# A change to a kernel

A Trainium2 kernel in Tile. Each change is traced through the code before it is run; then its result is given, and at the end why.

## The inputs

From the reference program:

~~~python
D_MODEL = 1024
BATCH = 1
SEQ = 256
DEPTH = 2
GRID_W = 64
CTX_LEN = 256
EPS = 1e-6
GLA_HEADS = 4
GLA_DK = 64
GLA_DV = 128
GLA_GATE_RANK = 16
GLA_GATE_NORM = 16.0
GLA_CHUNK = 64
MLA_HEADS = 4
MLA_NOPE = 128
MLA_ROPE = 64
MLA_V = 128
MLA_Q_RANK = 256
MLA_KV_RANK = 128
MLA_SCALE = (MLA_NOPE + MLA_ROPE) ** -0.5
ROPE_BASE = 10000.0
Q_BLOCK = 128
GLA_QK_W = GLA_HEADS * GLA_DK
GLA_V_W = GLA_HEADS * GLA_DV
MLA_V_W = MLA_HEADS * MLA_V
D_MIX = GLA_V_W + MLA_V_W
IN_PARTS = (('gla_q', GLA_QK_W), ('gla_k', GLA_QK_W), ('gla_v', GLA_V_W),
            ('gla_gf', GLA_GATE_RANK), ('gla_gb', GLA_GATE_RANK), ('gla_r', GLA_V_W),
            ('mla_cq', MLA_Q_RANK), ('mla_ckv', MLA_KV_RANK), ('mla_kr', MLA_ROPE))
D_IN = sum(w for _, w in IN_PARTS)
ALL_PARTS = tuple(n for n, _ in IN_PARTS)
CTX_STATE_PARTS = ('gla_k', 'gla_v', 'gla_gf', 'gla_gb', 'mla_ckv', 'mla_kr')
D_FF_DENSE = 2816
N_EXPERTS = 8
TOP_K = 2
D_FF_EXPERT = 3584
N_MOE = DEPTH // 2
def setup_inputs(seed: int = 0) -> dict:
    key = jax.random.key(seed)
    ks = iter(jax.random.split(key, 32))
    nrm = lambda shape, scale: jax.random.normal(next(ks), shape, jnp.float32) * scale
    gain = lambda shape: 1.0 + 0.02 * jax.random.normal(next(ks), shape, jnp.float32)
    D = D_MODEL
    return {
        'x': nrm((BATCH, SEQ, D), 1.0),
        'c': nrm((BATCH, D), 1.0),
        'ctx': nrm((BATCH, CTX_LEN, D), 1.0),
        'c_ctx': nrm((D,), 1.0),
        'w_mod': nrm((DEPTH, D, 6 * D), 0.5 * D ** -0.5),
        'b_mod': nrm((DEPTH, 6 * D), 0.02),
        'ln1_g': gain((DEPTH, D)),
        'ln2_g': gain((DEPTH, D)),
        'w_in': nrm((DEPTH, D, D_IN), D ** -0.5),
        'w_gla_g2': nrm((DEPTH, 2, GLA_GATE_RANK, GLA_QK_W), GLA_GATE_RANK ** -0.5),
        'b_gla_g2': nrm((DEPTH, 2, GLA_QK_W), 0.1),
        'gla_norm_g': gain((DEPTH, GLA_DV)),
        'mla_q_norm_g': gain((DEPTH, MLA_Q_RANK)),
        'w_uq': nrm((DEPTH, MLA_Q_RANK, MLA_HEADS * (MLA_NOPE + MLA_ROPE)), MLA_Q_RANK ** -0.5),
        'mla_kv_norm_g': gain((DEPTH, MLA_KV_RANK)),
        'w_ukv': nrm((DEPTH, MLA_KV_RANK, MLA_HEADS * (MLA_NOPE + MLA_V)), MLA_KV_RANK ** -0.5),
        'w_out': nrm((DEPTH, D_MIX, D), D_MIX ** -0.5),
        'ffn_w_gate': nrm((N_DENSE, D, D_FF_DENSE), D ** -0.5),
        'ffn_w_up': nrm((N_DENSE, D, D_FF_DENSE), D ** -0.5),
        'ffn_w_down': nrm((N_DENSE, D_FF_DENSE, D), D_FF_DENSE ** -0.5),
        'router_w': nrm((N_MOE, D, N_EXPERTS), D ** -0.5),
        'exp_w_gate': nrm((N_MOE, N_EXPERTS, D, D_FF_EXPERT), D ** -0.5),
        'exp_w_up': nrm((N_MOE, N_EXPERTS, D, D_FF_EXPERT), D ** -0.5),
        'exp_w_down': nrm((N_MOE, N_EXPERTS, D_FF_EXPERT, D), D_FF_EXPERT ** -0.5),
        'final_norm_g': gain((D,)),
    }
def setup_inputs(seed=0):
    import zlib
    import numpy as np
    out = dict(_drawn_inputs(seed))
    spreads = {}
    factors = {'ln1_g': 4.993,
     'ln2_g': 4.263,
     'b_gla_g2': 4.007,
     'gla_norm_g': 6.498,
     'mla_q_norm_g': 8.0,
     'mla_kv_norm_g': 8.0,
     'final_norm_g': 2.855}
    for name, (base, spread) in spreads.items():
        noise = np.random.default_rng([zlib.crc32(name.encode()), seed]).standard_normal(out[name].shape)
        drawn = base * np.exp(spread * noise) if base else spread * noise
        out[name] = jnp.asarray(drawn.astype(out[name].dtype))
    for name, factor in factors.items():
        out[name] = (out[name] * factor).astype(out[name].dtype)
    return out
~~~

## The kernel

This version passes the check below. Parts that the changes do not touch are left out, as marked.

~~~python
from contextlib import ExitStack
import numpy as np
import concourse.bass as bass
import concourse.tile as tile
from concourse import mybir
from concourse._compat import with_exitstack
F32 = mybir.dt.float32
F32R = mybir.dt.float32r
U8 = mybir.dt.uint8
U32 = mybir.dt.uint32
I32 = mybir.dt.int32
AF = mybir.ActivationFunctionType
ALU = mybir.AluOpType
AX = mybir.AxisListType
PSUM = bass.MemoryType.PSUM
P = 128
KD = 8
EPS = 1e-6
BS = [64, 32, 16, 8, 4, 2, 1]
NLEV = len(BS)
SCALE = 192.0 ** -0.5
FT0 = 22
PARTS = [(0, 8), (8, 8), (16, 6)]
NE = 8
NCH = 7
LOGEXP = "natural_log_exp_and_others"
(C_O32, C_ID, C_BC, C_ONE, C_S32, C_M256, C_M128, C_PERM, C_DUP, C_DUPS, C_COS, C_SIN, C_END) = (
    0, 32, 160, 672, 800, 832, 864, 896, 1024, 1152, 1280, 1536, 1792)
M_TRI, M_IOTA, M_FOLD, M_SLOT, M_END = 0, 128, 488, 496, 500
NS, MORE = 96, 1
V_BM, V_LN1, V_LN2, V_FIN, V_GLA, V_QN, V_KVN, V_C, V_END = 0, 96, 112, 128, 136, 138, 142, 144, 160
G_TM, G_KM, G_MK, G_END = 0, 1920, 2176, 2560
Q_W, K_W, E_W = 64 * NLEV, 64 * (NLEV - 1), 960
@with_exitstack
def backbone(ctx: ExitStack, tc: tile.TileContext, io, out, dbg=None, upto="all"):
    nc = tc.nc
    dbg = dbg or {}
    def dump(name, ap):
        if name in dbg:
            nc.sync.dma_start(dbg[name], ap)
    def pool(stack, name, bufs=1, **kw):
        return stack.enter_context(tc.tile_pool(name=name, bufs=bufs, reuse_waits="tile", **kw))
# ... lines 43 to 47 left out
    def bank(name, tag="pj"):
        return ps.tile([P, 512], F32, tag=tag, name=name, bufs=2)
    def log_exp_set():
        tc.keep_in_program_order(nc.scalar.preload_act_table_set(LOGEXP))
    log_exp_set()
    vec = cst.tile([P, V_END], F32, name="vec")
    nc.sync.dma_start(vec, io["vecs"])
    cf = cst.tile([P, C_END], F32, name="cf")
    nc.sync.dma_start(cf[:, :C_ID], io["cst"][:, :C_ID])
    ident = cf[:, C_ID:C_ID + P]
    one = cst.tile([P, 1], F32, name="one")
    nc.vector.memset(one, 1.0)
    eps = cst.tile([P, 1], F32, name="eps")
    nc.vector.memset(eps, EPS)
    def x_tile(name):
        return xp.tile([P, KD, 512], F32, tag="x", name=name)
    modT = [cst.tile([P, 48, 2], F32, name=f"modT{i}") for i in range(2)]
    lnneg = cst.tile([P, 40], F32, name="lnneg")
    nc.vector.tensor_scalar(lnneg, vec[:, V_LN1:V_GLA], -0.5, None, op0=ALU.mult)
    gneg = cst.tile([P, 8], F32, name="gneg")
    nc.vector.tensor_scalar(gneg, vec[:, V_GLA:V_C], -0.5, None, op0=ALU.mult)
    cs = cst.tile([P, KD, 38], F32, name="cs")
    nc.gpsimd.memset(cs, 0.0)
    sg = cst.tile([P, 16], F32, name="sg")
    def log_sigmoid(o, x):
        nc.scalar.activation(o, x, AF.Abs)
        nc.scalar.activation(o, o, AF.Exp, scale=-1.0)
        nc.scalar.activation(o, o, AF.Ln, bias=one)
        nc.vector.scalar_tensor_tensor(o, x, 0.0, o, op0=ALU.min, op1=ALU.subtract)
    cvec = vec[:, V_C:V_END]
    log_sigmoid(sg, cvec)
    nc.scalar.activation(sg, sg, AF.Exp)
    nc.vector.tensor_mul(cs[:, :, 6:8], cvec.rearrange("p (v k) -> p k v", v=2), sg.rearrange("p (v k) -> p k v", v=2))
    def mm3(o, ah, al, bh, bl, first, last):
        nc.tensor.matmul(o, ah, bh, start=first, stop=False)
        nc.tensor.matmul(o, ah, bl, start=False, stop=False)
        pe_last[:] = [nc.tensor.matmul(o, al, bh, start=False, stop=last).ins]
    def split(src, hi, lo, eng=None):
        nc.scalar.activation(hi, src, AF.Copy)
        (eng or nc.vector).tensor_sub(lo, src, hi.bitcast(F32))
    def rstd_of(ms, n, tp, tag, preload=False):
        ln = tp.tile([P, n], F32, tag="n1", name=f"ln_{tag}", bufs=1)
        if preload:
            log_exp_set()
        ins = nc.scalar.activation(ln, ms, AF.Ln, bias=eps)
        if preload:
            tc.keep_in_program_order(ins)
        y = tp.tile([P, n], F32, tag="n2", name=f"y_{tag}", bufs=1)
        moe_in["exp"] = nc.scalar.activation(y, ln, AF.Exp, scale=-0.5).ins
        a = tp.tile([P, n], F32, tag="n1", name=f"a_{tag}", bufs=1)
        nc.vector.scalar_tensor_tensor(a, ms, EPS, y, op0=ALU.add, op1=ALU.mult)
        nc.vector.tensor_mul(a, a, y)
        r = tp.tile([P, n], F32, tag="n3", name=f"r_{tag}", bufs=1)
        nc.vector.scalar_tensor_tensor(r, a, -3.0, y, op0=ALU.add, op1=ALU.mult)
        return r
    def token_sums(sq, nt, n, col, tag):
        q = n // 4
        st_ = bank(f"st_{tag}", "t0")[:, :q]
        for k in range(nt):
            s = sq(k)
            for j in range(4):
                nc.tensor.matmul(st_[32 * j:32 * j + 32], cf[:, col:col + 32], s[:, q * j:q * j + q],
                                 start=k == 0, stop=k == nt - 1)
        return st_
    def token_rs(st_, tp, tag, preload=False):
        q = st_.shape[1]
        rq = rstd_of(st_, q, tp, tag, preload)
        bc = bank(f"ms_{tag}", "t0")[:, :4 * q]
        for j in range(4):
            nc.tensor.matmul(bc[:, q * j:q * j + q], cf[:, C_BC + P * j:C_BC + P * j + P], rq, start=True, stop=True)
        return bc
    def x_sums(xT, tag, sq):
        def square(k):
            s = sq(k)
            if k % 2:
                nc.scalar.activation(s, xT[:, k], AF.Square)
            else:
                nc.vector.tensor_mul(s, xT[:, k], xT[:, k])
            return s
        return token_sums(square, KD, 512, C_O32, tag)
    def x_rs(st_, r, tp, tag, preload=False):
        nc.scalar.activation(r, token_rs(st_, tp, tag, preload), AF.Copy)
        return r
    def scales(layer, which, later=False):
        a = cst.tile([P, 8, 2], F32, tag="A", name=f"A{layer}{which}", bufs=2)
# ... lines 133 to 135 left out
        def fill_in(h):
            nc.vector.scalar_tensor_tensor(a[:, h], m[:, o + 8 + h.start:o + 8 + h.stop, :], 1.0,
                                           ln[:, h, None].to_broadcast([P, 4, 2]), op0=ALU.add, op1=ALU.mult)
# ... lines 139 to 143 left out
    def hl_tiles(name):
        hi = [hm.tile([P, 4, 512], F32R, tag="hi", name=f"{name}hi{i}", bufs=2) for i in range(2)]
        lo = [hm.tile([P, 4, 512], F32R, tag="lo", name=f"{name}lo{i}", bufs=2) for i in range(2)]
        def at(tiles):
            get = lambda k: tiles[k // 4][:, k % 4]
            get.whole = tiles
            return get
        return at(hi), at(lo)
    def modulated(xT, n, rs, a, b, hi, lo, tp, tag, ks=range(KD)):
        for k in ks:
            f = tp.tile([P, 512], F32, tag="f", name=f"f_{tag}{k}", bufs=5)
            ws = [slice(256 * s, 256 * s + 256) for s in range(n // 256)]
            if k % 2:
                nc.gpsimd.tensor_mul(f[:, :n], xT[:, k, :n], rs)
                for s, w in enumerate(ws):
                    nc.scalar.activation(f[:, w], f[:, w], AF.Identity, bias=b[:, k, s:s + 1], scale=a[:, k, s:s + 1])
                split(f[:, :n], hi(k)[:, :n], lo(k)[:, :n])
                continue
            for s, w in enumerate(ws):
                nc.vector.scalar_tensor_tensor(f[:, w], xT[:, k, w], a[:, k, s:s + 1], rs[:, w],
                                               op0=ALU.mult, op1=ALU.mult)
                nc.scalar.activation(hi(k)[:, w], f[:, w], AF.Identity, bias=b[:, k, s:s + 1])
                nc.vector.scalar_tensor_tensor(lo(k)[:, w], f[:, w], b[:, k, s:s + 1], hi(k)[:, w].bitcast(F32),
                                               op0=ALU.add, op1=ALU.subtract)
# ... lines 168 to 172 left out
    stream = pool(pre, "stream")
    def raw_tile(shape, name):
        return stream.tile(shape, F32, tag="raw", name=name, bufs=2)
    def w_split(src, n, name, eng=None, shape=None):
        hi = stream.tile([P, KD, P], F32R, tag="whi", name=f"{name}h", bufs=2)[:, :n]
        lo = stream.tile([P, KD, P], F32R, tag="wlo", name=f"{name}l", bufs=2)[:, :n]
        if shape:
            hi, lo = (v.rearrange("p (j k) c -> p j k c", **shape) for v in (hi, lo))
        split(src, hi, lo, eng)
        return hi, lo
    def mod_turn(m, chunks):
        layer, c = chunks[0]
        pm = stream.tile([P, 512], F32, tag="pm", name=f"pm{layer}_{c}", bufs=1)
        nc.scalar.activation(pm, m, AF.Copy)
        for s in range(4):
            pe_last[:] = [nc.tensor.transpose(m[:, s * P:(s + 1) * P], pm[:, s * P:(s + 1) * P], ident).ins]
        n = 2 * len(chunks)
        red = stream.tile([P, 4, 8], F32, tag="red", name=f"red{layer}_{c}", bufs=1)[:, :, :n]
        nc.vector.tensor_reduce(red, m.rearrange("p (s j r) -> p s r j", s=4, j=4)[:, :, :n, :], axis=AX.X, op=ALU.add)
        for i, (layer, c) in enumerate(chunks):
            bm = vec[:, V_BM + 48 * layer + 4 * c:V_BM + 48 * layer + 4 * c + 4]
            nc.vector.tensor_add(modT[layer][:, 4 * c:4 * c + 4, :], red[:, :, 2 * i:2 * i + 2],
                                 bm[:, :, None].to_broadcast([P, 4, 2]))
    def mod_group(chunks, src=None, tag="pj"):
        m = bank(f"mod{chunks[0][0]}_{chunks[0][1]}", tag)
        big = src is not None
        for i, (layer, c) in enumerate(chunks):
            at = 6 - 2 * i
            for h in range(2 if big else 4):
                n = 4 if big else 2
                raw = (src or stream).tile([P, n, 512], F32, tag="rm", name=f"rm{layer}_{c}_{h}", bufs=None if big else 2)
                w = io["w_mod"][layer, c]
                if big:
                    nc.sync.dma_start(raw.rearrange("p (h j) f -> p h j f", h=2),
                                      w[2 * h:2 * h + 2].rearrange("h p j f -> p h j f"))
                else:
                    nc.sync.dma_start(raw, w[h])
                for j in range(n):
                    k = n * h + j
                    g = k % 4
                    ins = nc.tensor.matmul(m[32 * g:32 * g + 32, :], cs[:, k, at:at + 32], raw[:, j, :],
                                           start=i == 0 and k < 4, stop=i == len(chunks) - 1 and k >= 4)
            pe_last[:] = [ins.ins]
            yield
        mod_turn(m, chunks)
        yield
    def mod_chunks(layer, groups, src=None):
        for g in groups:
            yield from mod_group([(layer, c) for c in g], src)
    def drain(steps):
        for _ in steps:
            pass
    xT = x_tile("x0")
    for h in range(2):
        nc.sync.dma_start(xT[:, 4 * h:4 * h + 4], io["xT"][:, 4 * h:4 * h + 4])
    nc.sync.dma_start(cf[:, C_ID:C_ONE], io["cst"][:, C_ID:C_ONE])
    rs0 = glc.tile([P, 512], F32, tag="tmr", name="rs0", bufs=1)
    boot = ExitStack()
    start = boot.enter_context(tc.tile_pool(name="start", bufs=6, side=SIDE_R, reuse_waits="tile"))
    x_rs(x_sums(xT, "l0", lambda k: start.tile([P, 512], F32, tag="sq", name=f"sq0{k}", bufs=2)), rs0, start, "l0")
    drain(mod_group([(0, 0), (0, 2)], start, "t2"))
    w_first = []
    def load_first(i):
        w_first.append(raw_tile([P, 2, KD, P], f"rw0_{2 * i}"))
        nc.sync.dma_start(w_first[i], io["w_in"][0, i].rearrange("p (j k c) -> p j k c", j=2, c=P))
    load_first(0)
    tmr = glc.tile([P, 2, E_W], F32R, tag="tmr", name="tmr", bufs=1)
    kmr = glc.tile([P, 2, P], F32R, name="kmr")
    mask = glc.tile([P, 6, 64], U8, name="mask")
    def gla_constants(tp):
        raw = tp.tile([P, G_KM], F32, tag="gcr", name="gcr", bufs=1)
        nc.sync.dma_start(raw, io["gcst"][:, G_TM:G_KM])
        nc.gpsimd.tensor_copy(tmr.rearrange("p a b -> p (a b)"), raw)
        raw = tp.tile([P, G_KM], F32, tag="gcr", name="gcr2", bufs=1)[:, :G_END - G_KM]
        nc.sync.dma_start(raw, io["gcst"][:, G_KM:])
        nc.gpsimd.tensor_copy(kmr.rearrange("p a b -> p (a b)"), raw[:, :G_MK - G_KM])
        nc.gpsimd.tensor_copy(mask.rearrange("p a b -> p (a b)"), raw[:, G_MK - G_KM:])
    def layer_mix(layer, xT, x_src, fill, end, begun=None):
        ctx_on = layer == 0
        NQ = 512 if ctx_on else 256
        with ExitStack() as ll:
            tmp = pool(ll, f"tmp{layer}")
            short = ll.enter_context(ExitStack())
            act = pool(short, f"act{layer}")
            w2 = act.tile([P, 512], F32, tag="w2", name="w2", bufs=1)
            nc.sync.dma_start(w2[64:97], io["w2"][:, layer])
            kc = act.tile([P, 512], F32, tag="kc", name="kc", bufs=1)
            cq = act.tile([P, 2, 512], F32, name="cq")
            ckv = act.tile([P, 512], F32, name="ckv")
# ... lines 262 to 266 left out
                def cut(p_, i):
                    hi, lo = w_split(w_first[p_][:, :, 4 * i:4 * i + 4], KD, f"w0_{p_}{i}", shape=dict(j=2))
                    return [(hi[:, j], lo[:, j]) for j in range(2)]
                def part(w, ts_, i, js):
                    for j in js:
                        k = 4 * i + j
                        for t in ts_:
                            hi, lo = w[t % 2 if len(w) == 2 else t]
                            mm3(oo[t], hi[:, j, :], lo[:, j, :], hhi(k), hlo(k), k == 0, k == KD - 1)
                def ordered(f, *args):
                    with tc.issue_after(pe_last[0]):
                        f(*args)
# ... lines 279 to 296 left out
                def rest():
                    part(w, range(4), 1, range(4))
                    yield from oo
# ... lines 300 to 360 left out
            if layer == 0:
                nc.sync.dma_start(cf[:, C_ONE:], io["cst"][:, C_ONE:])
                with tc.tile_pool(name="gcr", bufs=1, reuse_waits="tile") as gcr:
# ... lines 364 to 370 left out
            with ExitStack() as gl:
                g1p = pool(gl, f"gla{layer}")
                *gates, cross = gla_states(layer, g1p, tmp, kq, vt, kc, w2)
                go = g1p.tile([P, 4, NQ], F32, name=f"go{layer}")
                def latents(i):
                    o = proj(9 + i if i else 5, NQ if i else 512)
                    if i:
                        nc.scalar.activation(cq[:, i - 1, :NQ], o, AF.Copy)
                    else:
                        nc.scalar.activation(ckv, o, AF.Copy)
                        norm_kv()
                    if i == 2:
                        norm_q()
                def sq_of(src, n, tag):
                    s = tmp.tile([P, n], F32, tag="sq", name=f"sq_{tag}", bufs=2)
                    nc.scalar.activation(s, src, AF.Square)
                    return s
                def norm_kv():
                    st_ = token_sums(lambda k: sq_of(ckv, 512, f"ck{layer}"), 1, 512, C_M128, f"ck{layer}")
                    r = token_rs(st_, tmp, f"ck{layer}")
                    nc.vector.scalar_tensor_tensor(ckv, ckv, gneg[:, 6 + layer:7 + layer], r, op0=ALU.mult, op1=ALU.mult)
                def norm_q():
                    st_ = token_sums(lambda k: sq_of(cq[:, k, :NQ], NQ, f"cq{layer}{k}"), 2, NQ, C_M256, f"cq{layer}")
                    r = token_rs(st_, tmp, f"cq{layer}")
                    for k in range(2):
                        g = gneg[:, 2 + 2 * layer + k:3 + 2 * layer + k]
                        nc.vector.scalar_tensor_tensor(cq[:, k, :NQ], cq[:, k, :NQ], g, r, op0=ALU.mult, op1=ALU.mult)
                def out_gate(h):
                    o = proj(12 + h, NQ)
                    s = tmp.tile([P, NQ], F32, tag="f", name=f"sr{layer}_{h}", bufs=2)
                    log_sigmoid(s, o)
                    nc.scalar.activation(s, s, AF.Exp)
                    nc.vector.tensor_mul(go[:, h, :], o, s)
# ... lines 404 to 428 left out
            for t in range(KD):
                w_t = io["w_out"][layer, t // 2]
                if t < 2:
                    raw = stream.tile([P, 1, KD, P], F32, tag="rm", name=f"ro{layer}_{t}", bufs=2)
                    nc.sync.dma_start(raw, w_t[:, t:t + 1])
                elif t % 2 == 0:
# ... lines 435 to 438 left out
                    elif t == 4:
                        raw = glc.tile([P, 2, KD, P], F32, tag="tmr", name=f"ro{layer}_{t}", bufs=1)
# ... lines 441 to 459 left out
    def mla_queries(layer, NQ, m1, tmp, act, kc, cq):
# ... lines 461 to 465 left out
        def rope(dst, sw, tag):
            t = tmp.tile([P, 512], F32, tag="f", name=f"rp{layer}{tag}", bufs=2)[:, :256]
            nc.vector.tensor_mul(t, sw, sinT)
            nc.vector.tensor_mul(dst, dst, cosT)
            nc.vector.tensor_add(dst, dst, t)
        def whole(name):
            return tmp.tile([P, 512], F32, tag="f", name=f"{name}{layer}", bufs=2)
# ... lines 473 to 493 left out
        def queries(h):
            qn = m1.tile([P, 512], F32, tag="eq", name=f"qn{h}", bufs=2)[:, :NQ]
            o = bank(f"qn{layer}_{h}")[:, :NQ]
            for k in range(2):
                nc.tensor.matmul(o, wuq[:, k, 128 * h:128 * h + 128], cq[:, k, :NQ], start=k == 0, stop=k == 1)
            nc.scalar.activation(qn, o, AF.Copy)
            qa = m1.tile([P, 2, 512], F32R, tag="kz", name=f"qa{h}", bufs=2)[:, :, :NQ]
            o = bank(f"qa{layer}_{h}")[:, :NQ]
            nc.tensor.matmul(o, wukv[:, 0, h], qn, start=True, stop=True)
            split(o, qa[:, 0], qa[:, 1])
            return qa[:, 0], qa[:, 1]
        return kr, qr, queries, wukv
    def hi_lo(tp, hi_tag, lo_tag, n, name, lo_tp=None):
        return tuple(p_.tile([P, 512], F32R, tag=g, name=f"{name}_{g}", bufs=1)[:, :n]
                     for p_, g in ((tp, hi_tag), (lo_tp or tp, lo_tag)))
    def mla(layer, NQ, m1, tmp, ckv, mhi, mlo, kr, qr, queries, wukv):
# ... lines 510 to 519 left out
        for h in range(4):
# ... lines 521 to 524 left out
            u = tmp.tile([P, 512], F32, tag="sq", name=f"u{layer}_{h}", bufs=2)[:, :NQ]
            for grp in range(2 if ctx_on else 1):
                k0 = 0 if grp == 0 else 2
                nk = 4 - k0
                pth = m1.tile([P, 4, 256], F32R, tag="ek", name=f"pth{layer}_{h}{grp}", bufs=2)
                ptl = m1.tile([P, 4, 256], F32R, tag="qz", name=f"ptl{layer}_{h}{grp}", bufs=2)
                for qi in range(2):
# ... lines 532 to 537 left out
                    mx = tmp.tile([P, 4], F32, tag="mx", name=f"mx{layer}_{h}{q}", bufs=3)
                    nc.vector.reduce_max(mx[:, 0:1], s, axis=AX.X)
                    nc.vector.tensor_scalar(mx[:, 1:2], mx[:, 0:1], -SCALE, None, op0=ALU.mult)
                    pr = tmp.tile([P, 512], F32, tag="f", name=f"pr{layer}_{h}{q}", bufs=2)[:, :nk * P]
# ... lines 542 to 557 left out
    def gla_states(layer, g1, tmp, kq, vt, kc, w2):
        ctx_on = layer == 0
        ghi, glo = {}, {}
        for t in (2, 3, 0, 1):
            ghi[t] = g1.tile([P, 512], F32R, tag=f"gh{t}", name=f"ghi{t}", bufs=1)
            glo[t] = g1.tile([P, 512], F32R, tag=f"gl{t}", name=f"glo{t}", bufs=1)
        pst = g1.tile([P, 4, 2, 2, P], F32, name="pst")
        dps = bank(f"dps{layer}", "t2")
        for t in (2, 3, 0, 1):
# ... lines 567 to 569 left out
            a = tmp.tile([P, 512], F32, tag="sq", name=f"ga{layer}_{t}", bufs=2)
# ... lines 571 to 579 left out
            kt = tmp.tile([P, 512], F32, tag="f", name=f"kt{layer}_{t}", bufs=2)
# ... lines 581 to 595 left out
        dsum = tmp.tile([P, 512], F32, tag="sq", name=f"ds{layer}", bufs=2)
# ... lines 597 to 600 left out
        dec = g1.tile([P, 4, 4], F32, name="dec")
        nc.scalar.activation(dec, dtr.rearrange("p (c t r) -> p c t r", c=4, t=4)[:, :, :, 0], AF.Exp)
        S = {(3, 0): pst[:, 2, :, 0], (2, 1): pst[:, 3, :, 1]}
        for d, t, frm in ((0, 0, 3), (1, 1, 2), (0, 1, 0), (1, 0, 1)):
            src = S[frm, d]
            S[t, d] = dst = g1.tile([P, 2, P], F32, name=f"S{t}{d}")
# ... lines 607 to 609 left out
        cross = [g1.tile([P, P], F32, name=f"cross{hh}") for hh in range(2)]
# ... lines 611 to 613 left out
    def gla_tile(layer, t, g1, tmp, kq, vt, S, ghi, glo, cross):
        ts_ = slice(t * P, t * P + P)
        o = bank(f"o{layer}_{t}", "t2")
        ss = g1.tile([P, 4], F32, tag="ss", name=f"ss{layer}_{t}", bufs=2)
        for p_ in range(2):
            tag = f"{layer}_{t}{p_}"
            q, k = kq[:, 1, p_, ts_], kq[:, 0, p_, ts_]
            eq = g1.tile([P, 2, Q_W], F32, tag="eq", name=f"eq{tag}", bufs=2)
            ek = g1.tile([P, 2, 512], F32, tag="ek", name=f"ek{tag}", bufs=2)
            qz = g1.tile([P, 8, P], F32, tag="qz", name=f"qz{tag}", bufs=2)
            kz = g1.tile([P, 8, P], F32, tag="kz", name=f"kz{tag}", bufs=2)
# ... lines 625 to 641 left out
            for hh in range(2):
# ... lines 643 to 646 left out
                for slot, lv in enumerate((7, 0, 1, 2, 3, 4, 5, 6)):
                    ks = k if lv > 5 else kz[:, lv]
                    for i in range(2):
                        nc.tensor.matmul(w[halves[i], slot], ks[r, halves[i]], qz[r, lv, halves[1 - i if lv == 0 else i]],
                                         start=True, stop=True)
                at = g1.tile([P, 64], F32, tag="at", name=f"at{tag}{hh}", bufs=4)
                nc.scalar.activation(at, w[:, 0], AF.Copy)
                for i in range(2):
                    nc.scalar.activation(cross[hh][halves[i], halves[1 - i]], w[halves[i], 1], AF.Copy)
                for lv in range(1, NLEV):
                    nc.vector.copy_predicated(at, mask[:, lv - 1], w[:, lv + 1])
                oo = o[:, h * P:h * P + P]
                first = True
                for d in range(2):
                    if (t, d) in S:
# ... lines 662 to 664 left out
                for i in range(2):
                    nc.tensor.matmul(oo[halves[i]], at[halves[i]], vt[halves[i], t, h * P:h * P + P], start=False, stop=True)
                junk = tmp.tile([P, P], F32, tag="jk", name=f"jk{tag}{hh}", bufs=1)
                nc.scalar.activation(junk, oo, AF.Square, scale=128.0 ** -0.5, accum_out=ss[:, h:h + 1])
        rs = rstd_of(ss, 4, g1, f"o{layer}_{t}")
        on = tmp.tile([P, 512], F32, tag="sq", name=f"on{layer}_{t}", bufs=2)
        nc.vector.tensor_mul(on.rearrange("p (h v) -> p h v", h=4), o.rearrange("p (h v) -> p h v", h=4),
                             rs[:, :, None].to_broadcast([P, 4, P]))
        def done(go, mhi, mlo):
            tr = bank(f"tr{layer}_{t}", "t2")
            for h in range(4):
                nc.tensor.transpose(tr[:, h * P:h * P + P], on[:, h * P:h * P + P], ident)
            g = go[:, :, ts_]
            nc.vector.scalar_tensor_tensor(g, tr.rearrange("p (h t) -> p h t", h=4), gneg[:, layer:layer + 1], g,
                                           op0=ALU.mult, op1=ALU.mult)
            split(g, mhi.whole[0][:, :, ts_], mlo.whole[0][:, :, ts_], nc.gpsimd)
        return done
    def ffn(xT):
        with ExitStack() as ll:
            fm = ll.enter_context(tc.tile_pool(name="fm", bufs=4, reuse_waits="tile"))
            a2, sh2, g2 = scales(0, 1)
            hhi, hlo = hl_tiles("f")
            with ExitStack() as nl:
                md = pool(nl, "mdf", side=SIDE_R)
                st_ = x_sums(xT, "f", lambda k: md.tile([P, 512], F32, tag="sq", name=f"sqf{k}", bufs=8))
                rs = x_rs(st_, md.tile([P, 512], F32, name="rsf"), md, "f")
                modulated(xT, 512, rs, a2, sh2, hhi, hlo, md, "f")
            fp = pool(ll, "ffn")
            tmp = pool(ll, "ftmp")
            drain(mod_group([(0, 10), (0, 11), (1, 0), (1, 1)], fm))
            steps = mod_chunks(1, ((2, 3, 4, 5), (6, 7, 10, 11)), fm)
            for k0, nk in PARTS:
                ghi = fp.tile([P, KD, 512], F32R, tag="ghi", name=f"ghi{k0}")
                glo = fp.tile([P, KD, 512], F32R, tag="glo", name=f"glo{k0}")
                for t in range(nk):
                    raw = raw_tile([P, 2, KD, P], f"rg{k0 + t}")
                    nc.sync.dma_start(raw, io["w_gu"][k0 + t])
                    oo = []
                    for i in range(2):
                        hi, lo = w_split(raw[:, i], KD, f"g{k0 + t}{i}")
                        o = bank(f"gu{k0 + t}{i}", f"t{i}")
# ... lines 706 to 708 left out
                    s = tmp.tile([P, 512], F32, tag="f", name=f"sg{k0 + t}", bufs=2)
# ... lines 710 to 712 left out
                    next(steps, None)
                for t in range(KD):
                    if t % 2 == 0:
                        raw = raw_tile([P, 2, KD, P], f"rd{k0}_{t}")
                        nc.sync.dma_start(raw[:, :, :nk], io["w_d"][t // 2][:, :, k0:k0 + nk])
                    hi, lo = w_split(raw[:, t % 2, :nk], nk, f"d{k0}_{t}")
                    y = bank(f"yd{k0}_{t}", "t2")
                    for k in range(nk):
                        mm3(y, hi[:, k, :], lo[:, k, :], ghi[:, k, :], glo[:, k, :], k == 0, k == nk - 1)
                    for s in range(2):
                        w = slice(256 * s, 256 * s + 256)
                        nc.vector.scalar_tensor_tensor(xT[:, t, w], y[:, w], g2[:, t, s:s + 1], xT[:, t, w],
                                                       op0=ALU.mult, op1=ALU.add)
            sq = [hm.tile([P, 4, 512], F32, tag="lo", name=f"sq1{i}", bufs=2) for i in range(2)]
            log_exp_set()
            rs = x_rs(x_sums(xT, "l1", lambda k: sq[k // 4][:, k % 4]), glc.tile([P, 512], F32, name="rs1"), tmp, "l1")
            drain(mod_group([(1, 8), (1, 9)], fm, "t1"))
        dump("x1", xT)
        return rs
    def open_moe():
        a2, sh2, g2 = scales(1, 1)
        tok = pool(right, "tok", side=SIDE_R)
        raws = right.enter_context(ExitStack())
        mraw.extend((raws.enter_context(tc.tile_pool(name="mraw", bufs=8, side=SIDE_R, reuse_waits="tile")), raws))
        x = tok.tile([P, 2, 1024], F32, name="xtok")
        mc = tok.tile([P, M_END], F32, name="mc")
        nc.sync.dma_start(mc, io["mcst"])
        wr = tok.tile([P, KD, 32], F32, name="wr")
        nc.sync.dma_start(wr, io["w_r"])
        wsh = tok.tile([P, KD, NE], F32, name="wsh")
        nc.vector.tensor_mul(wsh, wr[:, :, :NE], sh2[:, :, 0:1].to_broadcast([P, KD, NE]))
        csum = tok.tile([P, NE], F32, name="csum")
        nc.vector.tensor_reduce(csum, wsh.rearrange("p k e -> p e k"), axis=AX.X, op=ALU.add)
        nc.vector.tensor_mul(wr, wr, a2[:, :, 0:1].to_broadcast([P, KD, 32]))
        lc = bank("lc", "t2")
        nc.tensor.matmul(lc[:, :NE], cf[:, C_ONE:C_ONE + P], csum, start=True, stop=True)
        lconst = tok.tile([P, NE], F32, name="lconst")
        nc.vector.tensor_copy(lconst, lc[:, :NE])
        lg = bank("lg", "t2")
        ss = tok.tile([P, 2, 5], F32, name="ss")
        moe_in.update(x=x, mc=mc, lg=lg, lconst=lconst, ss=ss, a2=a2, sh2=sh2, g2=g2)
        tb = {}
        def squares(part, src):
            junk = bank(f"junk{part}", "t2").rearrange("p (t c) -> p t c", t=2)
            for t in range(2):
                nc.scalar.activation(junk[:, t, :src.shape[2]], src[:, t], AF.Square, scale=1.0 / 32,
                                     accum_out=ss[:, t, part:part + 1])
        def each(xT, k):
            j = k % 4
            nc.tensor.matmul(lg[32 * j:32 * j + 32, :256], wr[:, k, :], xT[:, k, :256], start=k < 4, stop=k >= 4)
            solo = k >= 6
            kk = 0 if solo else k % 2
            if not kk:
                tb[0] = bank(f"tb{k}", f"t{(k if solo else k // 2) % 2}")
            o = tb[0].rearrange("p (t c) -> p t c", t=2)
            for t in range(2):
                nc.tensor.transpose(o[:, t, kk * P:kk * P + P], xT[:, k, t * P:t * P + P], ident)
            if solo or kk:
                k0 = k - kk
                w = slice(k0 * P, k * P + P)
                if solo:
                    squares(k - 3, o[:, :, :P])
                    nc.vector.tensor_copy(x[:, :, w], o[:, :, :P])
                else:
                    nc.scalar.activation(x[:, :, w], o, AF.Copy)
                    squares(k // 2, x[:, :, w])
        return each
    def moe(xT):
        mr = mraw[0]
        with ExitStack() as ll:
# ... lines 783 to 786 left out
            def token_rstd(i, s, tag, **kw):
                ms = tmp.tile([P, 2], F32, tag="ms", name=f"ms_{tag}", bufs=2)[:, :i]
                nc.vector.tensor_reduce(ms, s, axis=AX.X, op=ALU.add)
                return rstd_of(ms, i, tmp, tag, **kw)
            rs = token_rstd(2, ss, "m")
            rooted = moe_in["exp"]
            lgq = mp.tile([P, 256], F32, name="lgq")
# ... lines 794 to 797 left out
            lgs = mp.tile([P, 2, 8], F32, name="lgs")
# ... lines 799 to 802 left out
            tx = xp.tile([P, 2, 2, 1024], F32R, tag="x", name="tx")
# ... lines 804 to 806 left out
            mx = mp.tile([P, 2, 8], F32, name="mx")
            ix = mp.tile([P, 2, 8], U32, name="ix")
# ... lines 809 to 811 left out
            fx = mp.tile([P, 2, 2], F32, name="fx")
            nc.vector.tensor_copy(fx, ix[:, :, 0:2])
            oh = mp.tile([P, 2, 2, 8], F32, name="oh")
            nc.vector.tensor_tensor(oh, mc[:, None, None, M_IOTA:M_IOTA + 8].to_broadcast([P, 2, 2, 8]),
                                    fx[:, :, :, None].to_broadcast([P, 2, 2, 8]), op=ALU.is_equal)
            msel = mp.tile([P, 2, 8], F32, name="msel")
# ... lines 818 to 822 left out
            pos = mp.tile([P, 2, 8], F32, name="pos")
# ... lines 824 to 839 left out
            def load(src, name, home=None):
                if home is None:
                    home = free[rot[0] % len(free)]
                    rot[0] += 1
                tp, tag, bufs = home
                raw = tp.tile([P, 2048], F32, tag=tag, name=name, bufs=bufs)
                nc.sync.dma_start(raw, src)
                return raw
            def zeroed(shape, name, tp, dt=F32, **kw):
                z = tp.tile(shape, dt, name=name, **kw)
                (nc.vector if tp is ps else nc.gpsimd).memset(z.bitcast(F32), 0.0)
                return z
            G, U = (bank(n) for n in "GU")
            T, Tt = (bank(n, "t0") for n in ("T", "Tt"))
            Y, Y3 = (bank(n, "t1") for n in ("Y", "Y3"))
            back = zp.tile([P, 4, 256], F32R, name="back")
            yf = zeroed([P, 2, 512], "yf", zp)
            yhi, ylo = (zp.tile([P, 2, 512], F32R, name=n) for n in ("yhi", "ylo"))
            def select(e):
                sel = xsp.tile([P, 2, 2, NS], F32R, tag="sel", name=f"sel{e}", bufs=2)
                for i in range(2):
                    for t in range(2):
                        nc.vector.tensor_scalar(sel[:, t, i, :], iota, pos[:, t, e + i:e + i + 1], None, op0=ALU.is_equal)
                return sel
            def gather_pair(e, xs):
                sel = select(e)
                for k in range(KD):
                    o = bank(f"gx{e}_{k}", "t2")[:, :2 * NS]
                    for i, src in enumerate((thi, tlo)):
                        for t in range(2):
                            nc.tensor.matmul(o, src[:, t, k * P:k * P + P], sel[:, t].rearrange("p i s -> p (i s)"),
                                             start=i + t == 0, stop=i + t == 2)
                    nc.scalar.activation(xs[:, k].rearrange("p i s -> p (i s)"), o, AF.Identity, bias=sh2[:, k, 0:1],
                                         scale=a2[:, k, 0:1])
            def tokens_of(e):
                return xsp.tile([P, KD, 2, NS], F32, tag="xs", name=f"xs{e}", bufs=2)
            wts = mp.tile([P, 4, 2], F32, name="wts")
            comb = mp.tile([P, 2, 8], F32, name="comb")
            def weigh():
                nc.vector.tensor_sub(wts[:, 0], mx[:, :, 1], mx[:, :, 0])
                nc.scalar.activation(wts[:, 0], wts[:, 0], AF.Exp)
                nc.vector.tensor_scalar(wts[:, 1], wts[:, 0], 1.0, None, op0=ALU.add)
                nc.vector.reciprocal(wts[:, 2], wts[:, 1])
                nc.vector.tensor_mul(wts[:, 3], wts[:, 0], wts[:, 2])
                for t in range(2):
                    nc.vector.tensor_scalar(comb[:, t, :], oh[:, t, 0, :], wts[:, 2, t:t + 1], None, op0=ALU.mult)
                    nc.vector.scalar_tensor_tensor(comb[:, t, :], oh[:, t, 1, :], wts[:, 3, t:t + 1], comb[:, t, :],
                                                   op0=ALU.mult, op1=ALU.add)
            head = {}
            def weights_of(e, at, homes=(None, None)):
                return [head.pop((e, n, at), None) or load(io[n][e, at], f"{n}{e}_{at}", h)
                        for n, h in zip(("w_eg", "w_eu"), homes)]
            def early(e, at, homes=(None, None)):
                head.update({(e, n, at): r for n, r in zip(("w_eg", "w_eu"), weights_of(e, at, homes))})
# ... lines 894 to 902 left out
            cmax = mp.tile([P, 1], F32, name="cmax")
            nc.vector.reduce_max(cmax, count[:, :NE], axis=AX.X)
            cint = mp.tile([P, 1], I32, name="cint")
            nc.vector.tensor_copy(cint, cmax)
            over = mp.tile([P, NE], F32, name="over")
            nc.vector.tensor_scalar(over, count[:, :NE], 64.5, None, op0=ALU.is_gt)
            oint = mp.tile([P, NE], I32, name="oint")
            nc.vector.tensor_copy(oint, over)
            large = [nc.values_load(oint[0:1, e:e + 1], min_val=0, max_val=1) for e in range(NE)]
            where = zp.tile([P, NE, 256], F32, name="where")
            g2row, g2rest = (mp.tile([P, 512 // (1 + i)], F32, name=f"g2row{i}") for i in range(2))
            def lay_out():
# ... lines 915 to 920 left out
                for part, (n, dst) in enumerate(((2, g2row), (4, g2rest))):
                    o = bank(f"g2r{part}", "t2")
                    m = P // n
                    for k in range(KD):
                        dg = mp.tile([P, P], F32, tag="dg", name=f"dg{part}{k}", bufs=2)
# ... lines 926 to 930 left out
            def send_back(e):
                for q in range(4):
                    nc.vector.tensor_scalar(back[:, q], where[:, e], mc[:, M_SLOT + q:M_SLOT + q + 1], None,
                                            op0=ALU.is_equal)
            def outcome(big):
                for dh in range(2):
                    rows, rest = slice(64 * dh, 64 * dh + 64), slice(64 - 64 * dh, 128 - 64 * dh)
                    nc.vector.tensor_mul(yf[rows, dh], Y[rows], g2row[rows])
                    if big:
                        for v in range(2):
                            r = slice(rest.start + 32 * v, rest.start + 32 * v + 32)
                            nc.vector.tensor_mul(yf[r, dh, 256 * v:256 * v + 256], Y3[r, :256], g2rest[r])
                    else:
                        nc.gpsimd.memset(yf[rest, dh], 0.0)
                split(yf, yhi, ylo)
            def scatter(e):
                for dh in range(2):
                    for t in range(2):
                        o = bank(f"sc{e}_{dh}{t}", "t2")
                        for q in range(2):
                            w = slice(256 * q, 256 * q + 256)
                            for n, v in enumerate((yhi, ylo)):
                                nc.tensor.matmul(o[:, w], back[:, 2 * dh + q, t * P:t * P + P], v[:, dh, w],
                                                 start=n == 0, stop=n == 1)
                        w = slice(512 * dh, 512 * dh + 512)
                        nc.vector.scalar_tensor_tensor(x[:, t, w], o, comb[:, t, e:e + 1], x[:, t, w],
                                                       op0=ALU.mult, op1=ALU.add)
            def width(p):
                return 512 if p < 3 else 256
            def gate_up(e, p, xs, kt, raws, main, rest, step):
                i, N, nk = e % 2, width(p), 2 if p < 3 else 4
                raws = [r.rearrange("p (k h f) -> p k h f", k=nk, h=2) for r in raws]
# ... lines 963 to 978 left out
            def gated(e, p, big):
                N = width(p)
                s = mp.tile([P, 512], F32, tag="s", name=f"s{e}{p}{big}", bufs=2)[:, :N]
                tc.keep_in_program_order(nc.scalar.activation(s, G[:, :N], AF.Silu))
                nc.vector.tensor_mul(s, U[:, :N], s)
                s3 = None
                if big:
                    s3 = mp.tile([P, 512], F32, tag="s3", name=f"s3{e}{p}", bufs=2)[:, :N]
                    nc.scalar.activation(s3, T[:, :N], AF.Copy)
                return s, s3
            def turn(e, p, hid, big):
                N = width(p)
# ... lines 991 to 994 left out
                ht = mp.tile([P, 512], F32, tag="ht", name=f"ht{e}{p}{big}", bufs=2)[:, :N]
                nc.scalar.activation(ht, tr, AF.Copy)
                h3 = None
                if big:
# ... lines 999 to 1001 left out
                    h3 = mp.tile([P, 4, 2, 32], F32, tag="h3", name=f"h3{e}{p}", bufs=2)[:, :N // P]
                    sg3 = mp.tile([P, 4, 2, 32], F32, tag="sg3", name=f"sg3{e}{p}", bufs=1)[:, :N // P]
# ... lines 1004 to 1047 left out
            def soon(e):
                return tc.switch_hint({mybir.EngineType.PE: large[e]}, 2, f"size{e}")
# ... lines 1050 to 1085 left out
            lnrow = hm.tile([P, 1024], F32, tag="hi", name="lnrow", bufs=2)
# ... lines 1087 to 1092 left out
            fs = mp.tile([P, 2, 2], F32, name="fs")
            for n in range(2):
                for t in range(2):
                    junk = mp.tile([P, 512], F32, tag="sg", name=f"junk{n}{t}", bufs=2)
                    nc.scalar.activation(junk, x[:, t, 512 * n:512 * n + 512], AF.Square, scale=1.0 / 32,
                                         accum_out=fs[:, t, n:n + 1])
            res = hm.tile([P, 2, 1024], F32, tag="lo", name="res", bufs=2)
# ... lines 1100 to 1119 left out
    spill = dram.tile([P, KD, 256], F32, name="spill")
# ... lines 1121 to 1128 left out
def overflow(tc, nc, first, v):
    mc, pos, comb, x, thi, tlo, io, mr = (v[n] for n in ("mc", "pos", "comb", "x", "thi", "tlo", "io", "mr"))
    a2, sh2, g2, ident, ones, bank, mm3, split = (
        v[n] for n in ("a2", "sh2", "g2", "ident", "ones", "ps_bank", "mm3", "split"))
    one_up = M_IOTA + 1 + first
    with tc.tile_pool(name=f"ov{first}", bufs=1, reuse_waits="tile") as op, tc.For_i(0, NE, 1) as ev:
        pc = op.tile([P, 4], F32, name="pc")
# ... lines 1136 to 1138 left out
        sel = op.tile([P, 2, P], F32R, name="ovsel")
        sel_t = op.tile([P, 256], F32R, name="ovselT")
        w_slot = op.tile([P, 1], F32, name="ovw")
# ... lines 1142 to 1149 left out
        xhi = op.tile([P, KD, P], F32R, name="ovxhi")
        xlo = op.tile([P, KD, P], F32R, name="ovxlo")
        for k in range(KD):
# ... lines 1153 to 1156 left out
            f = op.tile([P, 512], F32, tag="sg", name=f"ovgf{k}", bufs=2)[:, :P]
# ... lines 1158 to 1160 left out
        def cut(src, name):
            hi = op.tile([P, 1024], F32R, tag="ehi", name=f"{name}h", bufs=2)
            lo = op.tile([P, 1024], F32R, tag="elo", name=f"{name}l", bufs=2)
            split(src, *(w.rearrange("p (k c) -> p k c", c=src.shape[2]) for w in (hi, lo)))
            return hi, lo
        def weights(n, at, width=None):
            src = io[n][bass.ds(ev, 1), at].rearrange("o p c -> p (o c)")
            if width is None:
                return src
            return src.rearrange("p (k h f) -> p k h f", k=2, h=2)[:, :, width]
        y = [bank(f"ovy{n}") for n in range(2)]
        for c in range(NCH):
            oo = []
            for i, n in enumerate(("w_eg", "w_eu")):
                o = bank(f"oveg{c}{i}", f"t{i}")
                for half in range(2):
                    raw = op.tile([P, 4, 512], F32, tag="raw", name=f"ovr{c}{i}{half}", bufs=3)
# ... lines 1178 to 1189 left out
            s = op.tile([P, 512], F32, tag="sg", name=f"ovs{c}", bufs=2)
# ... lines 1191 to 1195 left out
            hh = op.tile([P, 512], F32R, tag="hh", name=f"ovhh{c}", bufs=2)
            hl = op.tile([P, 512], F32R, tag="hl", name=f"ovhl{c}", bufs=2)
            split(tr, hh, hl)
            for half in range(2):
                raw = op.tile([P, 2, 1024], F32, tag="raw", name=f"ovd{c}{half}", bufs=3)
# ... lines 1201 to 1208 left out
        g2row = op.tile([P, 2, 512], F32, name="ovg2")
        for n in range(2):
            o = bank(f"ovg{n}", "t2")
            for q in range(4):
                dg = op.tile([P, P], F32, tag="dg", name=f"ovdg{n}{q}", bufs=2)
# ... lines 1214 to 1216 left out
        for n in range(2):
            f = op.tile([P, 512], F32, tag="sg", name=f"ovyf{n}", bufs=2)
            nc.vector.scalar_tensor_tensor(f, y[n], w_slot, g2row[:, n], op0=ALU.mult, op1=ALU.mult)
            yh = op.tile([P, 512], F32R, tag="hh", name=f"ovyh{n}", bufs=2)
            yl = op.tile([P, 512], F32R, tag="hl", name=f"ovyl{n}", bufs=2)
# ... lines 1222 to 1228 left out
SIDE_R = "right"
def constants():
# ... lines 1231 to 1276 left out
    return {"cst": c, "mcst": np.ascontiguousarray(m.astype(f)), "gcst": np.ascontiguousarray(g.astype(f))}
def layout(x, c, ctx, c_ctx, w_mod, b_mod, ln1_g, ln2_g, w_in, w_gla_g2, b_gla_g2, gla_norm_g,
           mla_q_norm_g, w_uq, mla_kv_norm_g, w_ukv, w_out, ffn_w_gate, ffn_w_up, ffn_w_down,
           router_w, exp_w_gate, exp_w_up, exp_w_down, final_norm_g):
# ... lines 1281 to 1320 left out
def build(arrays, dbg_shapes=None, upto="all"):
    import concourse.bacc as _bacc
    nc = _bacc.Bacc("TRN2", target_bir_lowering=False, num_devices=1)
    io = {n: nc.dram_tensor(f"in_{n}", v.shape, mybir.dt.from_np(v.dtype), kind="ExternalInput").ap()
          for n, v in arrays.items()}
    out = nc.dram_tensor("out_0", (P, 2, 1024), F32, kind="ExternalOutput").ap()
    dbg = {n: nc.dram_tensor(f"dbg_{n}", s, F32, kind="ExternalOutput").ap() for n, s in (dbg_shapes or {}).items()}
    with tile.TileContext(nc) as tc:
        backbone(tc, io, out, dbg, upto)
    return nc
def kernel(**inputs):
    from concourse.bass_utils import run_bass_kernel_spmd as _run
    arrays = layout(**{k: np.asarray(v) for k, v in inputs.items()})
    nc = build(arrays)
    r = _run(nc, [{f"in_{n}": v for n, v in arrays.items()}], core_ids=[0])
    o = r.results[0]["out_0"]
    return np.ascontiguousarray(o.transpose(1, 0, 2).reshape(1, 256, 1024))
~~~

## The check

Each version is built for the chip and then run in the instruction-level simulator with its race detector on. The run must end, and the outputs must be finite and agree with the reference within bounds. A version can fail by a data race, a semaphore race, a deadlock, NaN or inf, wrong values, a read of memory that it has not written, or a refusal by the build. The simulator fills memory that was never written with NaN and refuses most reads of bytes that still belong to an earlier tile. Tile gives a tile its slot at its first write; tiles of one tag take their slots in the order in which the code first writes them, while other ready work may be reordered; a deadlock over slots is found when the kernel is built. The race detector takes semaphore waits and drains, with what follows from them, as order. Queue order serves between TensorE's matmuls and transposes, except in the row-tile case below; on another engine it does not order a compute instruction's write after an earlier compute instruction's read, whatever the distance. It also counts as data races, when nothing orders them, two engines on one PSUM bank and 32-partition quadrant, reads included; two matmuls from different row tiles of one tiling mode into one bank and quadrant; and two Pool instructions in which different Q7 cores both read or both write the same 16 partitions, the cores being counted from each operand's start partition. A wait on an engine's compute instruction covers its earlier compute instructions. Most reads of SBUF or PSUM bytes last written under another tensor's name are refused, padding included.

## Change 1, to the kernel above

~~~diff
--- before.py
+++ after.py
@@ -62,6 +62,7 @@
     def x_tile(name):
         return xp.tile([P, KD, 512], F32, tag="x", name=name)
     modT = [cst.tile([P, 48, 2], F32, name=f"modT{i}") for i in range(2)]
+    nc.gpsimd.memset(modT[1], 0.0)
     lnneg = cst.tile([P, 40], F32, name="lnneg")
     nc.vector.tensor_scalar(lnneg, vec[:, V_LN1:V_GLA], -0.5, None, op0=ALU.mult)
     gneg = cst.tile([P, 8], F32, name="gneg")
@@ -216,6 +217,40 @@
             yield
         mod_turn(m, chunks)
         yield
+    def mod_sums(groups, src, tp):
+        for items in groups:
+            sums = {}
+            for layer, c in dict.fromkeys(i[:2] for i in items):
+                vs = [v for l_, c_, v in items if (l_, c_) == (layer, c)]
+                for h in range(2):
+                    raw = src.tile([P, 4, 512], F32, tag="rm", name=f"rm{layer}_{c}_{h}", bufs=None)
+                    nc.sync.dma_start(raw.rearrange("p (h j) f -> p h j f", h=2),
+                                      io["w_mod"][layer, c, 2 * h:2 * h + 2].rearrange("h p j f -> p h j f"))
+                    for j in range(4):
+                        k = 4 * h + j
+                        for v in vs:
+                            by = cs[:, k, 6 + v:7 + v]
+                            if k == 0:
+                                sums[layer, c, v] = tp.tile([P, 512], F32, tag="msum", name=f"ms{layer}_{c}_{v}", bufs=4)
+                            o = sums[layer, c, v]
+                            if k == 0:
+                                nc.vector.tensor_scalar(o, raw[:, j, :], by, None, op0=ALU.mult)
+                            else:
+                                nc.vector.scalar_tensor_tensor(o, raw[:, j, :], by, o, op0=ALU.mult, op1=ALU.add)
+                        yield
+            layer, c, _ = items[0]
+            m = bank(f"mod{layer}_{c}")
+            for g, i in enumerate(items):
+                nc.tensor.matmul(m[32 * g:32 * g + 32, :], cf[:, C_ONE:C_ONE + 32], sums[i], start=True, stop=True)
+            pm = stream.tile([P, 512], F32, tag="pm", name=f"pm{layer}_{c}", bufs=1)
+            nc.scalar.activation(pm, m, AF.Copy)
+            for s in range(4):
+                nc.tensor.transpose(m[:, s * P:(s + 1) * P], pm[:, s * P:(s + 1) * P], ident)
+            turned = m.rearrange("p (s g r) -> p g s r", s=4, g=4)
+            for g, (layer, c, v) in enumerate(items):
+                b = V_BM + 48 * layer + 4 * c
+                nc.vector.tensor_add(modT[layer][:, 4 * c:4 * c + 4, v], turned[:, g, :, 0], vec[:, b:b + 4])
+            yield
     def mod_chunks(layer, groups, src=None):
         for g in groups:
             yield from mod_group([(layer, c) for c in g], src)
@@ -691,8 +726,11 @@
                 modulated(xT, 512, rs, a2, sh2, hhi, hlo, md, "f")
             fp = pool(ll, "ffn")
             tmp = pool(ll, "ftmp")
-            drain(mod_group([(0, 10), (0, 11), (1, 0), (1, 1)], fm))
-            steps = mod_chunks(1, ((2, 3, 4, 5), (6, 7, 10, 11)), fm)
+            both = [[(layer, c + i, v) for i in range(2) for v in range(2)] for layer, c in ((0, 10), (1, 0), (1, 2))]
+            steps = mod_sums(both + [[(1, c + i, 0) for i in range(4)] for c in (4, 8)], fm, tmp)
+            def step(n):
+                for _ in range(n):
+                    next(steps, None)
             for k0, nk in PARTS:
                 ghi = fp.tile([P, KD, 512], F32R, tag="ghi", name=f"ghi{k0}")
                 glo = fp.tile([P, KD, 512], F32R, tag="glo", name=f"glo{k0}")
@@ -702,6 +740,7 @@
                     oo = []
                     for i in range(2):
                         hi, lo = w_split(raw[:, i], KD, f"g{k0 + t}{i}")
+                        step(2)
                         o = bank(f"gu{k0 + t}{i}", f"t{i}")
                         for k in range(KD):
                             mm3(o, hi[:, k, :], lo[:, k, :], hhi(k), hlo(k), k == 0, k == KD - 1)
@@ -710,12 +749,12 @@
                     nc.scalar.activation(s, oo[0], AF.Silu)
                     nc.vector.tensor_mul(s, oo[1], s)
                     split(s, ghi[:, t, :], glo[:, t, :])
-                    next(steps, None)
                 for t in range(KD):
                     if t % 2 == 0:
                         raw = raw_tile([P, 2, KD, P], f"rd{k0}_{t}")
                         nc.sync.dma_start(raw[:, :, :nk], io["w_d"][t // 2][:, :, k0:k0 + nk])
                     hi, lo = w_split(raw[:, t % 2, :nk], nk, f"d{k0}_{t}")
+                    step(2)
                     y = bank(f"yd{k0}_{t}", "t2")
                     for k in range(nk):
                         mm3(y, hi[:, k, :], lo[:, k, :], ghi[:, k, :], glo[:, k, :], k == 0, k == nk - 1)
@@ -726,7 +765,7 @@
             sq = [hm.tile([P, 4, 512], F32, tag="lo", name=f"sq1{i}", bufs=2) for i in range(2)]
             log_exp_set()
             rs = x_rs(x_sums(xT, "l1", lambda k: sq[k // 4][:, k % 4]), glc.tile([P, 512], F32, name="rs1"), tmp, "l1")
-            drain(mod_group([(1, 8), (1, 9)], fm, "t1"))
+            drain(steps)
         dump("x1", xT)
         return rs
     def open_moe():
~~~

### Trace

1. The hunks in order.
 - Hunk 1: `nc.gpsimd.memset(modT[1], 0.0)`, SBUF tile `[P, 48, 2]` in `cst`.
 - Hunk 2: new generator `mod_sums`. It uses tag `rm` in `src`, new tag `msum` (4 bufs) in `tp`, a `pj` bank, `stream` tag `pm`, `cf[:, C_ONE:C_ONE+32]`, `cs`, `vec` and `modT`.
 - Hunk 3: in `ffn`, the drained group (0,10),(0,11),(1,0),(1,1) and the lazy groups become one lazy generator over five groups, with `step(n)`.
 - Hunks 4 and 5: `step(2)` after each `w_split` in gate/up and down; `next(steps, None)` goes.
 - Hunk 6: `drain(mod_group([(1, 8), (1, 9)], fm, "t1"))` becomes `drain(steps)`.

2. Yields. The inner `yield` stands level with `for v in vs`, so it runs once per `j`: 4 per `h`, 8 per chunk. One more follows the turn.
 - Groups 1 to 3 have 2 chunks each: 17 yields, together 51.
 - Groups 4 and 5 have 4 chunks each: 33 yields, together 66.
 - Total: 117.
 - Calls: parts with nk = 8 give 8·2·2 + 8·2 = 48, twice; nk = 6 gives 24 + 16 = 40. Total 136.

 All 117 are used up before the loops end, and `drain(steps)` would catch any remainder.

3. Is `g2` of layer 0 read before chunks 10 and 11 are written? Its first read is `g2[:, t, s:s + 1]` in the first down loop. Part 0's gate/up loop makes 32 calls. The 17th, at t = 4, i = 0, runs the matmuls, the turn and the adds into `modT[0][:, 40:48]`. The write is traced 15 calls before the down loop starts. The body of `scales` is partly left out, but `scales(0, 1)` already stood ahead of the old drain of (0,10). A value copied out of those columns there would have preceded their write in the old version too, and the passing version got the right gate, so a later-read view fits. The move leaves that relation as it was.

4. Chunk coverage. `both` gives (0,10),(0,11),(1,0),(1,1),(1,2),(1,3) with v = 0 and 1. The rest are (1,4..7) and (1,8..11) with v = 0. Layer 1 is therefore complete for v = 0. For v = 1, columns 16 to 47 hold the memset zero.
 Does any real token use them? In `fill_in` the scale columns start at `o + 8`, so shift is chunks 0–1, scale 2–3 and gate 4–5 for the mixer. Both v exist for shift and scale, which normalise context tokens. Layer 1 has `NQ = 256`, so its outputs cover only the first 256 tokens, v = 0. The MoE reads `sh2[:, k, 0:1]`, `a2[:, k, 0:1]` and `xT[:, k, :256]`. `scales(1, 1)` may compute both v over all eight columns, and there the zeros give a finite `1·ln`. Without the memset those would be unwritten bytes; with it they are written under the same tile's name.

5. Weight indexing. The old big path used `w[2 * h:2 * h + 2]` with `w = io["w_mod"][layer, c]`, and k = 4h + j. The new slice `io["w_mod"][layer, c, 2 * h:2 * h + 2]` has the same rearrangement and k. For h = 1, j = 3, k = 7.
 Vector index: before, the window `cs[:, k, 6-2i:38-2i]` put column 6 in row 2i and column 7 in row 2i+1. Now `cs[:, k, 6 + v:7 + v]` picks the same columns directly.

6. Accumulation. k = 0 writes `o` by `tensor_scalar`; k = 1..7 run `raw * by + o` in place. The k = 0 test creates one tile per (layer, c, v), kept in `sums`. For h = 1 the dictionary still holds it. The operands are full 128-partition fp32 SBUF tiles, both inputs start in quadrant 0, and `by` is `[P, 1]` fp32. The output overlays `o` element for element. Tile orders the same-engine dependency, which the Trainium skill's VectorE page says needs a semaphore.

7. `msum` slots. Each group has exactly 4 sums: 2 chunks × 2 v, or 4 × 1. Could a fifth first write wait on a reader that stands after it? Group 2's first sum is traced after group 1's four matmuls, the last readers. Those need only the sums and a `pj` bank, so no cycle arises.
 `rm` in `fm`, 4 slots: each raw is read by at most 8 vector instructions before the next load is traced. The old tail's tag `t1` is no longer needed.

8. Partition reduction. `m[32g:32g+32, :]` = ones[128 × 32]ᵀ × sums[128 × 512]. g = 0..3 covers all 128 partitions. Each matmul writes 512 fp32, one bank, in its own quadrant. A start flag clears only bank × written quadrant (the Trainium skill, PSUM page), so the four do not clear each other. K is 128 in all four, so they are not different row tiles.
 Are the stationary values one? `constants` is left out, but `cf[:, C_ONE:C_ONE + P]` sums `csum` over partitions for the router constant, which would be wrong otherwise. Those columns are loaded in layer 0's mix by `cf[:, C_ONE:]`, before `ffn`.

9. Turn. `pm` copies the whole bank, all 128 partitions written. Transposes refill `m`, so column 128s + 32g + r holds row 32g + r of block s. `"p (s g r) -> p g s r"` with s = g = 4 gives r = 32, and `turned[:, g, :, 0]` is `[P, 4]` with step 128. The destination `modT[layer][:, 4c:4c+4, v]` and `vec[:, b:b+4]` are both `[P, 4]`. For item (0,10,1): g = 1, columns 33, 161, 289, 417; destination 40..43, v = 1; bias at V_BM + 40. This agrees with the old `red` plus `bm`. One input is PSUM and one SBUF, legal on VectorE. The ScalarE read of `m`, the transposes over it and the vector reads are one tile's accesses, which Tile serialises.

10. Shadowed names. In `vs`, the comprehension's `l_, c_, v` leave the loop's `layer, c` intact. `sums[i]` uses the item tuple, the same key form. Tile names (`mod0_10`, `mod1_0`, `mod1_2`, `mod1_4`, `mod1_8`) do not repeat.

11. In `ffn`, `pe_last` is no longer set by the mod matmuls. `mm3` sets it in each gate/up and down product, so any later `issue_after(pe_last[0])` would name an instruction already traced. It would point back to an older instruction.

12. Space. `msum` adds 4 × 2048 = 8 KiB in `ftmp`. The printed tiles in `ffn` are roughly: `stream` 42 KiB, `hm` 32, `fm` 32, `ghi`/`glo` 32, one `x` slot 16, and `cst`, `glc` and `ftmp` about 26. That is near 180 KiB, then 188 of about 208. The pool declarations are left out, so the slot count of `x` is unseen and the total is not firm.

13. Rounding. Eight sequential fp32 multiply-adds, then an fp32 ones product, replace an fp32 matmul over the same terms. The difference is at rounding level.

14. Weighing. No fault was found on order, slots, banks, indices or coverage. The riskiest new access is the read of `g2` for layer 0, now fed lazily; it is closed by `step(2)` in the gate/up loop, which reaches the 17th call before the first down read. The residual risk is the space total and unseen readers of `modT`. The forecast is a pass.

Verdict before the run: it passes the check (chance of passing: 86 in 100).

### Result

The version passed the check. It also gave the right result on a Trainium2 chip.

## Why change 1 passed

A near version read memory that it had not written, or went out of bounds:

~~~text
RuntimeError: Attempt to read data for sbuf tensor modT1_79 (id: 11) accessed memory that's partially uninitialized
~~~

From that version to this one:

~~~diff
--- before.py
+++ after.py
@@ -63,4 +63,5 @@
         return xp.tile([P, KD, 512], F32, tag="x", name=name)
     modT = [cst.tile([P, 48, 2], F32, name=f"modT{i}") for i in range(2)]
+    nc.gpsimd.memset(modT[1], 0.0)
     lnneg = cst.tile([P, 40], F32, name="lnneg")
     nc.vector.tensor_scalar(lnneg, vec[:, V_LN1:V_GLA], -0.5, None, op0=ALU.mult)
~~~

Layer 1 no longer computes every modulation column. `both` gives chunks (1,0) to (1,3) with v = 0 and 1; `[[(1, c + i, 0) for i in range(4)] for c in (4, 8)]` gives chunks 4 to 11 with v = 0 only. Columns 16 to 47 of `modT[1]` for v = 1 therefore have no other writer. The printed `fill_in` still reads both v: `m[:, o + 8 + h.start:o + 8 + h.stop, :]` feeds a `[P, 4, 2]` result, and for `scales(1, 1)` that likely covers columns 32 to 39. The lines binding `m` and `o` are left out.

`nc.gpsimd.memset(modT[1], 0.0)` is the line that keeps this legal. The near version differs by that line alone and stopped on `modT1_79 ... partially uninitialized`. The message names the tile, not the reader, so `fill_in` is the likely one. The deciding rule, stated in the check and enforced by the message, is that a VectorE read like `fill_in`'s may not touch unwritten bytes, even where the value goes unused.

The zeros stay harmless in the printed uses: the MoE takes `a2[:, k, 0:1]` and `sh2[:, k, 0:1]`, and layer 1 has `NQ = 256`. The chip run of this version was right. The near version on a chip is not run.

The trace in hindsight. Step 4 decided it: it counted columns 16 to 47 for v = 1 as memset zero and said that without the memset they would be unwritten. It left open that `scales(1, 1)` "may compute both v"; the printed `fill_in` does.
Step 9 is false in "columns 33, 161, 289, 417": 128s + 32g with g = 1 gives 32, 160, 288, 416.
Step 14 ranked "the read of `g2` for layer 0" as the riskiest access. The near version's run shows that the read of `modT[1]` fails without the memset, so that read deserved the weight.
Steps 3 and 4 leaned on the left-out body of `scales`, step 8 on `constants`, step 12 on unseen pool lines. The result settles the space total, the ones columns and the late write of layer 0's gate.

To carry over. When a change stops computing part of a tile, list the columns left without a writer and check every read that still spans them, including reads whose values nobody uses.
